# Split-precision products in the RWKV and MLP layers: the three partial products now accumulate into one 256-column PSUM region

A Trainium2 kernel in Tile, reviewed for correctness before it was run.

## The reference

~~~python
import jax, jax.numpy as jnp
from jax import lax
import numpy as np
D_MODEL = 2048
BATCH = 1
SEQ = 256
DEPTH = 2
N_A_LAYERS = DEPTH // 2
N_B_LAYERS = DEPTH - N_A_LAYERS
RWKV_HEAD_DIM = 64
RWKV_HEADS = D_MODEL // RWKV_HEAD_DIM
DECAY_LORA = max(32, int(round(1.8 * D_MODEL ** 0.5 / 32)) * 32)
AAA_LORA = max(32, int(round(1.8 * D_MODEL ** 0.5 / 32)) * 32)
GATE_LORA = max(32, int(round(0.6 * D_MODEL ** 0.8 / 32)) * 32)
N_MIX = 6
GN_EPS = 64e-5
L2_EPS = 1e-12
HEAD_DIM = 64
N_Q_HEADS = D_MODEL // HEAD_DIM
N_KV_HEADS = max(1, N_Q_HEADS // 8)
Q_PER_KV = N_Q_HEADS // N_KV_HEADS
WINDOW = 128
BLOCK = 128
ROPE_THETA = 10000.0
D_FF = 4 * D_MODEL
RMS_EPS = 1e-6
kernel_name = "yoco_rwkv7_swa_sink_hybrid"
def rms_norm(x, gain):
    xf = x.astype(jnp.float32)
    y = xf * lax.rsqrt(jnp.mean(xf * xf, axis=-1, keepdims=True) + RMS_EPS)
    return (y * gain.astype(jnp.float32)).astype(x.dtype)
def rope(x, pos):
    half = x.shape[-1] // 2
    inv_freq = jnp.power(ROPE_THETA, -jnp.arange(half, dtype=jnp.float32) / half)
    ang = pos.astype(jnp.float32)[:, None] * inv_freq[None, :]
    cos = jnp.cos(ang)[None, :, None, :]
    sin = jnp.sin(ang)[None, :, None, :]
    xf = x.astype(jnp.float32)
    x1, x2 = xf[..., :half], xf[..., half:]
    return jnp.concatenate([x1 * cos - x2 * sin, x2 * cos + x1 * sin], axis=-1).astype(x.dtype)
def squared_relu_mlp(xn, w_up, w_down):
    return jnp.square(jax.nn.relu(xn @ w_up)) @ w_down
def wkv7_scan(r, decay, k, v, a, b):
    bsz, _, h, n = r.shape
    def step(S, inp):
        r_t, w_t, k_t, v_t, a_t, b_t = inp
        sa = jnp.einsum('bhvk,bhk->bhv', S, a_t)
        S = S * w_t[:, :, None, :] + sa[..., None] * b_t[:, :, None, :] + v_t[..., None] * k_t[:, :, None, :]
        y_t = jnp.einsum('bhvk,bhk->bhv', S, r_t)
        return S, y_t
    xs = (jnp.moveaxis(r, 1, 0), jnp.moveaxis(decay, 1, 0), jnp.moveaxis(k, 1, 0),
          jnp.moveaxis(v, 1, 0), jnp.moveaxis(a, 1, 0), jnp.moveaxis(b, 1, 0))
    S0 = jnp.zeros((bsz, h, n, n), jnp.float32)
    _, y = lax.scan(step, S0, xs)
    return jnp.moveaxis(y, 0, 1)
def rwkv7_time_mix(xn, mix, w_rkv, w0, w1, w2, a0, a1, a2, g1, g2, k_k, k_a, r_k, ln_w, ln_b, w_out):
    bsz, t, c = xn.shape
    h, n = RWKV_HEADS, RWKV_HEAD_DIM
    f32 = jnp.float32
    xx = jnp.pad(xn[:, :-1], ((0, 0), (1, 0), (0, 0))) - xn
    lerp = lambda i: xn + xx * mix[i]
    r = lerp(0) @ w_rkv[0]
    k = lerp(1) @ w_rkv[1]
    v = lerp(2) @ w_rkv[2]
    w_log = -jax.nn.softplus(-(w0 + jnp.tanh(lerp(3) @ w1) @ w2).astype(f32)) - 0.5
    decay = jnp.exp(-jnp.exp(w_log))
    a = jax.nn.sigmoid((a0 + (lerp(4) @ a1) @ a2).astype(f32))
    g = jax.nn.sigmoid(lerp(5) @ g1) @ g2
    kk = (k * k_k).astype(f32).reshape(bsz, t, h, n)
    kk = kk / jnp.maximum(jnp.sqrt(jnp.sum(kk * kk, axis=-1, keepdims=True)), L2_EPS)
    k = k.astype(f32) * (1.0 + (a - 1.0) * k_a.astype(f32))
    rh = r.astype(f32).reshape(bsz, t, h, n)
    kh = k.reshape(bsz, t, h, n)
    vh = v.astype(f32).reshape(bsz, t, h, n)
    ah = a.reshape(bsz, t, h, n)
    y = wkv7_scan(rh, decay.reshape(bsz, t, h, n), kh, vh, -kk, kk * ah)
    mu = jnp.mean(y, axis=-1, keepdims=True)
    var = jnp.mean(jnp.square(y - mu), axis=-1, keepdims=True)
    y = (y - mu) * lax.rsqrt(var + GN_EPS)
    y = y * ln_w.astype(f32).reshape(h, n) + ln_b.astype(f32).reshape(h, n)
    y = y + jnp.sum(rh * kh * r_k.astype(f32), axis=-1, keepdims=True) * vh
    y = y.reshape(bsz, t, c).astype(xn.dtype)
    return (y * g) @ w_out
def banded_sink_attention(q, k, v, sinks):
    bsz, t, _, d = q.shape
    nb = t // BLOCK
    qb = q.reshape(bsz, nb, BLOCK, N_KV_HEADS, Q_PER_KV, d)
    kb = k.reshape(bsz, nb, BLOCK, N_KV_HEADS, d)
    vb = v.reshape(bsz, nb, BLOCK, N_KV_HEADS, d)
    padw = ((0, 0), (1, 0), (0, 0), (0, 0), (0, 0))
    k_band = jnp.concatenate([jnp.pad(kb[:, :-1], padw), kb], axis=2)
    v_band = jnp.concatenate([jnp.pad(vb[:, :-1], padw), vb], axis=2)
    s = jnp.einsum('bnqkgd,bnskd->bnkgqs', qb, k_band).astype(jnp.float32) * (d ** -0.5)
    qpos = jnp.arange(BLOCK)[:, None] + BLOCK
    kpos = jnp.arange(2 * BLOCK)[None, :]
    diff = qpos - kpos
    in_window = (diff >= 0) & (diff < WINDOW)
    not_pad = (jnp.arange(nb)[:, None, None] > 0) | (kpos[None] >= BLOCK)
    valid = in_window[None] & not_pad
    s = jnp.where(valid[None, :, None, None], s, -jnp.inf)
    sink = jnp.broadcast_to(
        sinks.astype(jnp.float32).reshape(N_KV_HEADS, Q_PER_KV)[None, None, :, :, None, None],
        s.shape[:-1] + (1,))
    p = jax.nn.softmax(jnp.concatenate([s, sink], axis=-1), axis=-1)[..., :-1]
    o = jnp.einsum('bnkgqs,bnskd->bnqkgd', p.astype(v.dtype), v_band)
    return o.reshape(bsz, t, N_Q_HEADS, d)
def swa_cross_layer(xn, k_shared, v_shared, pos, w_q, q_norm, sinks, w_o):
    bsz, t, _ = xn.shape
    q = (xn @ w_q).reshape(bsz, t, N_Q_HEADS, HEAD_DIM)
    q = rope(rms_norm(q, q_norm), pos)
    o = banded_sink_attention(q, k_shared, v_shared, sinks)
    return o.reshape(bsz, t, N_Q_HEADS * HEAD_DIM) @ w_o
def setup_inputs(seed: int = 0) -> dict:
    key = jax.random.key(seed)
    ks = list(jax.random.split(key, 40))
    f32 = jnp.float32
    nxt = lambda: ks.pop()
    nrm = lambda shape, scale: jax.random.normal(nxt(), shape, f32) * scale
    D, nA, nB = D_MODEL, N_A_LAYERS, N_B_LAYERS
    H, N = RWKV_HEADS, RWKV_HEAD_DIM
    return {
        "x": nrm((BATCH, SEQ, D), 1.0),
        "a_norm": 1.0 + nrm((nA, D), 0.02),
        "a_mix": jax.random.uniform(nxt(), (nA, N_MIX, D), f32),
        "a_w_rkv": nrm((nA, 3, D, D), D ** -0.5),
        "a_w0": jax.random.uniform(nxt(), (nA, D), f32, -6.0, 0.0),
        "a_w1": nrm((nA, D, DECAY_LORA), D ** -0.5),
        "a_w2": nrm((nA, DECAY_LORA, D), 0.1 * DECAY_LORA ** -0.5),
        "a_a0": nrm((nA, D), 0.5),
        "a_a1": nrm((nA, D, AAA_LORA), D ** -0.5),
        "a_a2": nrm((nA, AAA_LORA, D), 0.1 * AAA_LORA ** -0.5),
        "a_g1": nrm((nA, D, GATE_LORA), D ** -0.5),
        "a_g2": nrm((nA, GATE_LORA, D), GATE_LORA ** -0.5),
        "a_k_k": 0.85 + nrm((nA, D), 0.05),
        "a_k_a": 1.0 + nrm((nA, D), 0.05),
        "a_r_k": nrm((nA, H, N), 0.1),
        "a_ln_x_w": 1.0 + nrm((nA, D), 0.02),
        "a_ln_x_b": nrm((nA, D), 0.02),
        "a_w_out": nrm((nA, D, D), D ** -0.5),
        "mlp_norm": 1.0 + nrm((DEPTH, D), 0.02),
        "mlp_w_up": nrm((DEPTH, D, D_FF), D ** -0.5),
        "mlp_w_down": nrm((DEPTH, D_FF, D), D_FF ** -0.5),
        "kv_norm": 1.0 + nrm((D,), 0.02),
        "w_kv": nrm((D, 2 * N_KV_HEADS * HEAD_DIM), D ** -0.5),
        "k_norm": 1.0 + nrm((HEAD_DIM,), 0.02),
        "b_norm": 1.0 + nrm((nB, D), 0.02),
        "b_w_q": nrm((nB, D, N_Q_HEADS * HEAD_DIM), D ** -0.5),
        "b_q_norm": 1.0 + nrm((nB, HEAD_DIM), 0.02),
        "b_sinks": nrm((nB, N_Q_HEADS), 0.5),
        "b_w_o": nrm((nB, N_Q_HEADS * HEAD_DIM, D), (N_Q_HEADS * HEAD_DIM) ** -0.5),
    }
def reference(x, a_norm, a_mix, a_w_rkv, a_w0, a_w1, a_w2, a_a0, a_a1, a_a2, a_g1, a_g2,
              a_k_k, a_k_a, a_r_k, a_ln_x_w, a_ln_x_b, a_w_out,
              mlp_norm, mlp_w_up, mlp_w_down,
              kv_norm, w_kv, k_norm,
              b_norm, b_w_q, b_q_norm, b_sinks, b_w_o):
    bsz, t, _ = x.shape
    pos = jnp.arange(t, dtype=jnp.int32)
    h = x
    k_shared = None
    v_shared = None
    for layer in range(DEPTH):
        if layer < N_A_LAYERS:
            i = layer
            h = h + rwkv7_time_mix(rms_norm(h, a_norm[i]), a_mix[i], a_w_rkv[i], a_w0[i], a_w1[i], a_w2[i],
                                   a_a0[i], a_a1[i], a_a2[i], a_g1[i], a_g2[i], a_k_k[i], a_k_a[i],
                                   a_r_k[i], a_ln_x_w[i], a_ln_x_b[i], a_w_out[i])
        else:
            if layer == N_A_LAYERS:
                kv = rms_norm(h, kv_norm) @ w_kv
                k_s, v_s = jnp.split(kv, 2, axis=-1)
                k_shared = rope(rms_norm(k_s.reshape(bsz, t, N_KV_HEADS, HEAD_DIM), k_norm), pos)
                v_shared = v_s.reshape(bsz, t, N_KV_HEADS, HEAD_DIM)
            j = layer - N_A_LAYERS
            h = h + swa_cross_layer(rms_norm(h, b_norm[j]), k_shared, v_shared, pos,
                                    b_w_q[j], b_q_norm[j], b_sinks[j], b_w_o[j])
        h = h + squared_relu_mlp(rms_norm(h, mlp_norm[layer]), mlp_w_up[layer], mlp_w_down[layer])
    return h
_drawn_inputs = setup_inputs
def setup_inputs(seed=0):
    import zlib
    import numpy as np
    out = dict(_drawn_inputs(seed))
    spreads = {}
    factors = {'a_norm': 2.826,
     'a_w1': 8.0,
     'a_w2': 8.0,
     'a_k_k': 2.78,
     'a_ln_x_w': 5.281,
     'a_ln_x_b': 5.145,
     'kv_norm': 8.0,
     'k_norm': 8.0,
     'b_norm': 8.0,
     'b_q_norm': 8.0,
     'b_sinks': 64.0}
    for name, (base, spread) in spreads.items():
        noise = np.random.default_rng([zlib.crc32(name.encode()), seed]).standard_normal(out[name].shape)
        drawn = base * np.exp(spread * noise) if base else spread * noise
        out[name] = __import__('jax').numpy.asarray(drawn.astype(out[name].dtype))
    for name, factor in factors.items():
        out[name] = (out[name] * factor).astype(out[name].dtype)
    return out
~~~

## The kernel before

This version passed the check below.

Parts that the change does not touch are left out, as marked.

~~~python
import math
from collections import deque
from itertools import chain
from contextlib import ExitStack
import numpy as np
import concourse.bass as bass
import concourse.tile as tile
from concourse import mybir
F32 = mybir.dt.float32
F32R = mybir.dt.float32r
AF = mybir.ActivationFunctionType
ALU = mybir.AluOpType
AX = mybir.AxisListType
P = 128
T = 256
D = 2048
KT = D // P
NPAIR = 16
NCH = 4
FF = 8192
RMS_EPS = 1e-6
GN_EPS = 64e-5
EM = math.exp(-0.5)
NXA, NXB = 32, 16
F1 = (5.0, 0.7, 3.0, 2.5, 3.0)
FM = 1.4
FS = 1.3
SIDE = 0.6
LW = 17.0
LP = 4.5
M0 = 17
PH, PR = 6, (5, 8)
PG = 4
PB = dict(acc=2, ps=2, mg=2, y=1, gn=1)
WB = dict(rv=3, bt=2, st=2, sv=2, ta=2, sq=2, ei=2, nr=2, mk=1)
VECS = ["a_norm", "mix0", "mix1", "mix2", "mix3", "mix4", "mix5", "w0", "a0", "k_k", "k_a", "r_k",
        "ln_w", "ln_b", "mlp_norm0", "kv_norm", "b_norm", "mlp_norm1"]
VI = {n: i for i, n in enumerate(VECS)}
# ... lines 39 to 76 left out
CST, CAT = _consts()
# ... lines 78 to 84 left out
class K:
# ... lines 86 to 93 left out
    def vec(self, name, kt):
        i = VI[name] * KT + kt
        return self.par[:, i:i + 1]
    def xlt(self, name, dt=F32R, tag="xa"):
        shape = [P, 2, T] if dt == F32R else [P, 512]
        return self.xl.tile(shape, dt, tag=tag, bufs=NXA if tag == "xa" else NXB, name=name)
    def t2(self, tag, name):
        return self.wk.tile([P, 512], F32, tag=tag, bufs=WB[tag], name=name)
    def ps(self, name, tag="ps"):
        return self.pp.tile([P, 512], F32, tag=tag, bufs=PB[tag], name=name)
    def acc(self, name):
        self.nacc += 1
        return self.ps(name, self.acc_tags[self.nacc % len(self.acc_tags)])
    def split(self, raw, q, name):
        return self.high_low(raw[q // 2][:, (q % 2) * 512:(q % 2 + 1) * 512], name)
    def high_low(self, src, name):
        nc = self.nc
        k, n = src.shape
        wh = self.wsp.tile([P, 512], F32R, tag="wh", name=f"wh_{name}")[:k, :n]
        wl = self.wsp.tile([P, 512], F32R, tag="wl", name=f"wl_{name}")[:k, :n]
        nc.scalar.activation(wh, src, AF.Copy)
        nc.vector.tensor_tensor(wl, src, wh.bitcast(F32), ALU.subtract)
        return wh, wl
    def load(self, src, name):
        raws = []
        for a in range(0, src.shape[1], 1024):
            b = min(a + 1024, src.shape[1])
            raw = self.wraw.tile([P, 1024], F32, tag="raw", name=f"raw_{name}_{a}")
            self.nc.sync.dma_start(raw[:, :b - a], src[:, a:b])
            raws.append(raw)
        return raws
    def gemm_c(self, src, xt, name):
        nc = self.nc
        raw = self.load(src.rearrange("p k c -> p (k c)"), name)
        ps = self.acc(f"ps_{name}")
        for q in range(4):
            wh, wl = self.split(raw, q, f"{name}_{q}")
            for j in range(4):
                kt = 4 * q + j
                nc.tensor.matmul(ps, wh[:, j * P:(j + 1) * P], xt[kt].rearrange("p a t -> p (a t)"),
                                 start=(kt == 0), stop=False, skip_group_check=True)
                nc.tensor.matmul(ps[:, :T], wl[:, j * P:(j + 1) * P], xt[kt][:, 0, :],
                                 start=False, stop=(kt == KT - 1), skip_group_check=True)
        return ps
    def gemm_t(self, srcs, xt, name, evac):
        nc = self.nc
        pss = [self.acc(f"ps_{name}_{t}") for t in range(2)]
        nk = 4 * len(srcs)
        def part(t, kb, wh, wl):
            tt = slice(t * P, (t + 1) * P)
            nc.tensor.matmul(pss[t], xt[kb][:, 0, tt], wh, start=(kb == 0), stop=False)
            nc.tensor.matmul(pss[t], xt[kb][:, 1, tt], wh, start=False, stop=False)
            nc.tensor.matmul(pss[t], xt[kb][:, 0, tt], wl, start=False, stop=(kb == nk - 1))
        todo = []
        for g, src in enumerate(srcs):
            raw = self.load(src.rearrange("p k c -> p (k c)"), f"{name}_{g}")
            for q in range(4):
                kb = 4 * g + q
                todo.append((kb, *self.split(raw, q, f"{name}_{g}_{q}")))
                if kb != nk - 2:
                    with self.tc.manual_schedule(engines={mybir.EngineType.PE}):
                        for t in range(2):
                            for w in todo:
                                part(t, *w)
                    todo = []
        for t in range(2):
            evac(t, pss[t])
    def rsqrt(self, v, n, name):
        y = self.sm.tile([P, n], F32, tag=f"ry{n}", bufs=2, name=f"y_{name}")
        self.nc.gpsimd.tensor_tensor(y, v, self.mhalf[:, :n], ALU.pow)
        return y
    def rstd(self, h, name, vector=False):
        nc = self.nc
        ss = self.sm.tile([P, 2, 4], F32, tag="ss", name=f"ss_{name}")
        for t in range(2):
            for n in range(4):
                on_v = vector and n % 2 == 0
                if vector:
                    junk = self.t2("sv" if on_v else "ei", f"junk_{name}{t}{n}")
                else:
                    junk = self.sm.tile([P, 512], mybir.dt.bfloat16, tag="junk", name=f"junk_{name}{t}{n}")
# ... lines 175 to 179 left out
        v = self.sm.tile([P, 2], F32, tag="ssv", name=f"v_{name}")
        nc.vector.tensor_reduce(v, ss, AX.X, ALU.add)
        nc.vector.tensor_scalar(v, v, 1.0 / D, RMS_EPS, ALU.mult, ALU.add)
        return self.rsqrt(v, 2, name)
    def rstd_row(self, rs, name):
        nc = self.nc
        ps = self.ps(f"rb_{name}")
        for t in range(2):
            dg = self.sm.tile([P, P], F32, tag="dg", name=f"dg_{name}{t}")
            nc.vector.tensor_scalar(dg, self.c("ident"), rs[:, t:t + 1], None, ALU.mult)
            nc.tensor.matmul(ps[:, t * P:(t + 1) * P], self.ones, dg, start=True, stop=True)
        rb = self.sm.tile([P, T], F32, tag="rb", name=f"rbs_{name}")
        nc.scalar.activation(rb, ps[:, :T], AF.Copy)
        return rb
    def xT(self, h, gains, name, tags, banks=("ps",)):
        res = [[] for _ in gains]
        for g in range(KT // 2):
            self.xT_part(g, h, gains, name, tags, banks, res)
        return res
    def xT_part(self, g, h, gains, name, tags, banks, res):
# ... lines 200 to 206 left out
        for jj in range(2):
            kt = 2 * g + jj
            src = ps[:, jj * T:(jj + 1) * T]
            for i, gn in enumerate(gains):
                x = self.xlt(f"x_{name}{i}_{kt}", F32R, tags[i][kt // 8])
                nc.scalar.activation(x[:, 0, :], src, AF.Copy, scale=self.vec(gn, kt))
                nc.vector.scalar_tensor_tensor(x[:, 1, :], src, self.vec(gn, kt), x[:, 0, :].bitcast(F32),
                                               ALU.mult, ALU.subtract)
                res[i].append(x)
    def run(self):
        tc, nc, d = self.tc, self.nc, self.d
        with ExitStack() as es:
            self.cp = es.enter_context(tc.tile_pool(name="cp", bufs=1))
            self.xl = es.enter_context(tc.tile_pool(name="xl", bufs=1))
            self.wraw = es.enter_context(tc.tile_pool(name="wraw", bufs=4))
            self.wsp = es.enter_context(tc.tile_pool(name="wsp", bufs=3))
            self.cst = self.cp.tile([P, CST.shape[1]], F32, name="cst")
            self.par = self.cp.tile([P, len(VECS) * KT], F32, name="par")
            self.ones = self.cp.tile([P, P], F32, name="ones")
# ... lines 226 to 229 left out
            self.mhalf = self.cp.tile([P, 8], F32, name="mhalf")
            h = None
            nc.vector.memset(self.mhalf, -0.5)
            self.pp = es.enter_context(tc.tile_pool(name="pp", bufs=1, space=bass.MemoryType.PSUM))
            self.nacc = 0
            for stop, accs, part in (("rwkv", ("acc",), self.rwkv_in_order),
# ... lines 236 to 239 left out
                with tc.tile_pool(name=f"sm{stop}", bufs=1) as self.sm:
# ... lines 241 to 255 left out
    def rwkv_in_order(self, h):
        with self.tc.manual_schedule(engines={mybir.EngineType.PE}):
            return self.rwkv()
    def fill(self, us):
        self.due = max(self.due, -2.0) + us
        while self.due > 0 and self.queue:
            c = next(self.queue[0], None)
            if c is None:
                self.queue.popleft()
            else:
                self.due -= c
                self.sdue += c
            while self.sdue > SIDE and self.side:
                self.side.popleft()()
                self.sdue -= SIDE
        if not self.queue:
            self.due = 0.0
    def drain(self, gen):
        for _ in gen:
            pass
    def product(self, src, xt, name, done, bank="acc"):
        nc = self.nc
        src = src.rearrange("p k c -> p (k c)")
        ps = self.ps(f"ps_{name}", bank)
        for q in range(4):
            if q % 2 == 0:
                raw = self.load(src[:, 512 * q:512 * q + 1024], f"{name}_{q}")
            wh, wl = self.split(raw, q % 2, f"{name}_{q}")
            for j in range(4):
                kt = 4 * q + j
                nc.tensor.matmul(ps, wh[:, j * P:(j + 1) * P], xt[kt].rearrange("p a t -> p (a t)"),
                                 start=(kt == 0), stop=False, skip_group_check=True)
                nc.tensor.matmul(ps[:, :T], wl[:, j * P:(j + 1) * P], xt[kt][:, 0, :],
                                 start=False, stop=(kt == KT - 1), skip_group_check=True)
                if kt == KT - 1:
                    done(ps)
                yield 0.32
    def rwkv(self):
        tc, nc, d = self.tc, self.nc, self.d
        with ExitStack() as es:
            wk = es.enter_context(tc.tile_pool(name="wk", bufs=1))
            dr = es.enter_context(tc.tile_pool(name="dr", bufs=1, space=bass.MemoryType.DRAM))
            self.wk = wk
            self.queue, self.due, self.ob = deque(), 0.0, {}
            self.side, self.sdue = deque(), 0.0
            self.sp = [dr.tile([2, P, S1W - T], F32, name=f"sp{c}") for c in range(NPAIR // 2)]
            self.za = [dr.tile([64, 32, 64], F32, name=f"za{i}") for i in range(2)]
            self.zx = [dr.tile([4, 32, 32, 64], F32, name=f"zx{i}") for i in range(2)]
            hv = self.cp.tile([P, 4 * KT], F32, name="hv")
            def pv(name):
                i = VI[name] * KT
                return self.par[:, i:i + KT]
            nc.vector.tensor_scalar(hv[:, 0:16], pv("w0"), 0.5, None, ALU.mult)
            nc.vector.tensor_scalar(hv[:, 16:32], pv("a0"), 0.5, None, ALU.mult)
            nc.vector.tensor_scalar(hv[:, 32:48], pv("k_a"), 0.5, None, ALU.mult)
            nc.vector.tensor_scalar(hv[:, 48:64], pv("k_a"), -0.5, 1.0, ALU.mult, ALU.add)
            self.hv = hv
            self.bones = self.cp.tile([P, P], F32R, name="bones")
            nc.vector.tensor_copy(self.bones, self.c("bones"))
            x = self.load_h0
            rs = self.rstd(x, "x", True)
            xn = [None] * KT
            banks = ("acc", "acc", "mg", "mg", "ps", "ps", "y", "gn")
            xps = []
            for g in range(KT // 2):
                if g % 2 == 0:
                    for t in range(2):
                        if t == 0:
                            nc.vector.tensor_scalar(x[t][g // 2], x[t][g // 2], rs[:, t:t + 1], None, ALU.mult)
                        else:
                            nc.scalar.activation(x[t][g // 2], x[t][g // 2], AF.Copy, scale=rs[:, t:t + 1])
                ps = self.ps(f"xT{g}", banks[g])
                for jj in range(2):
# ... lines 329 to 333 left out
            def lerp(i, kt, dst):
                nc.vector.scalar_tensor_tensor(dst, xn[kt][:, T:], self.vec(f"mix{i}", kt), xn[kt][:, :T],
                                               ALU.mult, ALU.add)
            def lerp_pool(i, kt, dst):
                nc.scalar.activation(dst, xn[kt][:, T:], AF.Copy, scale=self.vec(f"mix{i}", kt))
                nc.gpsimd.tensor_tensor(dst, dst, xn[kt][:, :T], ALU.add)
            def lerp_hl(i, nm, kt, f):
                lf = wk.tile([P, T], F32, tag="lf", bufs=2, name=f"lf{nm}{kt}")
                f(i, kt, lf)
                o = self.xlt(f"l{nm}{kt}")
                nc.scalar.activation(o[:, 0, :], lf, AF.Copy)
                nc.vector.tensor_tensor(o[:, 1, :], lf, o[:, 0, :].bitcast(F32), ALU.subtract)
                return o
            def key_done(s):
                ks = self.t2("rv", f"k_{s}").rearrange("p (j t) -> p j t", j=2)
                return ks, [lambda ps, j=j: self.join(ks[:, j], ps, f"k{2 * s + j}") for j in range(2)]
            xk = [None] * KT
            kss = {}
            first = []
# ... lines 353 to 356 left out
            for q in range(4):
                with tc.high_priority(offset=0):
                    for kt in range(4 * q, 4 * q + 4):
                        xn[kt] = self.xlt(f"xn{kt}", F32, "xb")
                        src = xps[kt // 2][:, (kt % 2) * T:(kt % 2 + 1) * T]
                        nc.scalar.activation(xn[kt][:, :T], src, AF.Copy, scale=self.vec("a_norm", kt))
                        nc.gpsimd.tensor_tensor(xn[kt][:, T + 1:], xn[kt][:, :T - 1], xn[kt][:, 1:T], ALU.subtract)
                        nc.gpsimd.tensor_scalar(xn[kt][:, T:T + 1], xn[kt][:, 0:1], -1.0, None, ALU.mult)
# ... lines 365 to 370 left out
            def lora1(i, wname, m, nm, bank, lf_, tags, lfs=None):
# ... lines 372 to 375 left out
                lfs = {} if lfs is None else lfs
                for kt in range(KT):
                    if kt % per == 0:
                        raw = self.load(d[wname][:, kt:kt + per, :].rearrange("p k c -> p (k c)"), f"{nm}{kt}")[0]
                    for k in range(kt, min(kt + 4, KT)):
                        if k not in lfs:
                            lfs[k] = self.t2(tags[k % len(tags)], f"lf{nm}{k}")[:, :T]
# ... lines 383 to 385 left out
                    for (a, b), ps in zip(groups, pss):
                        nc.tensor.matmul(ps[:b - a], raw[:, o + a:o + b], lf, start=(kt == 0 and a == 0),
                                         stop=(kt == KT - 1), skip_group_check=True)
                    if kt == KT - 1:
                        lora_out[nm] = pss
                    yield 0.43 * len(groups)
            lora_out = {}
            self.hwa = [wk.tile([96, 2, T], F32R, name=f"hwa{i}") for i in range(2)]
# ... lines 394 to 399 left out
            nc.scalar.activation(hwa[:, 0], lora_out["w1"][0][:96], AF.Tanh)
            nc.scalar.activation(hwa[:, 1], lora_out["a1"][0][:96], AF.Copy)
            nc.scalar.activation(self.hwa[0], hwa, AF.Copy)
            nc.vector.tensor_tensor(self.hwa[1], hwa, self.hwa[0].bitcast(F32), ALU.subtract)
            lfg, gt = {}, {}
# ... lines 405 to 409 left out
            def g_lora():
                yield from lora1(5, "g1", 256, "g1", "acc", None, (), lfg)
                sg = self.pair2("rv", "sg")
                for j, gp in enumerate(lora_out["g1"]):
                    nc.scalar.activation(sg[:, j, :], gp, AF.Tanh, scale=0.5)
                nc.vector.tensor_scalar(sg, sg, 0.5, 0.5, ALU.mult, ALU.add)
                self.sg = [wk.tile([P, 2, T], F32R, name=f"sg{i}") for i in range(2)]
                nc.scalar.activation(self.sg[0], sg, AF.Copy)
                nc.vector.tensor_tensor(self.sg[1], sg, self.sg[0].bitcast(F32), ALU.subtract)
            def take(gen, n):
# ... lines 420 to 427 left out
            for z in self.zx:
                for q in range(4):
                    nc.sync.dma_start(z.rearrange("b r q t -> (b r q t)").rearrange("(a p t) -> a p t", a=4, p=P)[q], zero)
            xr, xv = [None] * KT, [None] * KT
            rvs = {}
            def rv_product(p, i):
# ... lines 434 to 445 left out
            for s in range(8):
# ... lines 447 to 453 left out
                if s == 0:
                    for kt in range(KT):
                        self.side.append(lambda kt=kt: xr.__setitem__(kt, lerp_hl(0, "r", kt, lerp)))
                if s == 6:
                    for kt in range(KT):
                        self.side.append(lambda kt=kt: lerp_g(kt))
                    for kt in range(4):
# ... lines 461 to 593 left out
    def join(self, dst, ps, name):
        nc = self.nc
        lo = self.wk.tile([P, T], F32, tag="lo", bufs=1, name=f"lo_{name}")
# ... lines 597 to 600 left out
    def key_low(self, p):
        nc, d, wk = self.nc, self.d, self.wk
        J = range(2)
        pd = wk.tile([P, 2, NCH, 65], F32, tag="pd", bufs=1, name=f"pd{p}")
        nc.gpsimd.memset(pd[:, :, :, 0:1], 0.0)
        ta = self.pair2("ta", f"ta{p}")
        raw = self.wraw.tile([P, 1024], F32, tag="raw", name=f"raw_wa{p}")[:96, :512]
# ... lines 608 to 624 left out
    def key_norm(self, p, k, side):
        nc = self.nc
        J = range(2)
# ... lines 628 to 637 left out
        v8 = self.sm.tile([P, 8], F32, tag="v8", bufs=2, name=f"v8_{p}")
        nc.vector.tensor_scalar(v8, pn[:, :8], 1e-24, None, ALU.max)
        rn = self.rsqrt(v8, 8, f"kn{p}")
        R = self.t2("nr", f"R{p}").rearrange("p (a h e) -> p a h e", a=4, h=2)
        nc.scalar.activation(R.rearrange("p a h e -> p (a h) e"), rn.unsqueeze(2).broadcast_to([P, 8, 64]), AF.Copy,
                             scale=-1.0)
        S1 = [self.wk.tile([P, S1W], F32, tag="S1", bufs=2, name=f"S1_{p + j}") for j in J]
        V = [s1_views(x) for x in S1]
# ... lines 646 to 657 left out
    def key_mid(self, p, k, side):
        nc = self.nc
        J = range(2)
# ... lines 661 to 678 left out
    def key_high(self, p, V, ats):
        nc, wk = self.nc, self.wk
        H = [slice(0, 64), slice(64, 128)]
        for j in range(2):
            q = p + j
            _, A, BK, _, _, _ = V[j]
# ... lines 685 to 688 left out
            AT = wk.tile([P, NCH, 64], F32, tag="t1", bufs=10, name=f"AT{q}")
# ... lines 690 to 716 left out
    def merges(self, c, ats):
        nc = self.nc
        H = [slice(0, 64), slice(64, 128)]
        lo, hi = [[slice(64 * h + a, 64 * h + a + 32) for h in range(2)] for a in (0, 32)]
        A, B = slice(0, 32), slice(32, 64)
# ... lines 722 to 727 left out
        X, XT = two(tx, "X"), two(ty, "XT")
# ... lines 729 to 747 left out
        X = X[1]
# ... lines 749 to 753 left out
        for h in range(2):
            nc.vector.tensor_tensor(X[lo[h], :, :, A], ps[lo[h], :, :, A], X[lo[h], :, :, A], ALU.add)
        nc.vector.tensor_tensor(XT[1], ps2, XT[1], ALU.add)
        yield 2.0
        ps = mm("p32_", hi, lo, at, B, X, A)
        Qv = two("sv", "Q32")[1]
        for h in range(2):
            nc.scalar.activation(Qv[hi[h], :, :, A], ps[hi[h], :, :, A], AF.Copy)
        yield 0.7
        ps = mm("xt32_", lo, hi, each(Qv), A, XT[1], B)
        nc.scalar.activation(XT[1][lo[0], :, :, B], ps[lo[0], :, :, B], AF.Copy)
        nc.vector.tensor_copy(XT[1][lo[1], :, :, B], ps[lo[1], :, :, B])
        nc.sync.dma_start(self.sp[c][:, :, S1W - 2 * T:].rearrange("i p t -> p i t"),
                          XT[0].rearrange("p (i t) -> p i t", i=2))
        yield 0.7
    def prep_load(self, p):
        S1 = self.wk.tile([P, S1W], F32, tag="S1", bufs=2, name=f"S1b_{p}")
        self.nc.sync.dma_start(S1[:, T:], self.sp[p // 2][p % 2])
        return {"S1": S1}
    def prep(self, p, rv, st):
# ... lines 774 to 776 left out
        RA = S1[:, :2 * T].rearrange("p (a c t) -> p c a t", a=2, c=NCH)
        H = [slice(0, 64), slice(64, 128)]
        r, v = rv[:, :T], rv[:, T:]
        nc.vector.tensor_tensor(R, self.c4(r), E[:, :, 1:], ALU.mult)
        SC = [[None] * NCH for _ in range(2)]
        msc = self.c("msc")
        pss = [self.ps(f"sc{p}{h}").rearrange("p (c t) -> p c t", c=NCH) for h in range(2)]
        for c in range(NCH):
            for h in range(2):
                nc.tensor.matmul(pss[h][:, c, :], BK[H[h], c].rearrange("p a t -> p (a t)"), RA[H[h], c],
                                 start=True, stop=True)
        for a in (0, 2):
            for h in range(2):
                x = wk.tile([P, 2, P], F32, tag="t1", bufs=10, name=f"SC{p}{h}{a}")
# ... lines 791 to 796 left out
        ST = self.t2("st", f"ST{p}").rearrange("p (c h t) -> p c h t", c=NCH, h=2)
        SV = self.t2("sv", f"SV{p}").rearrange("p (c h t) -> p c h t", c=NCH, h=2)
        BT = self.t2("bt", f"BT{p}").rearrange("p (h c t) -> p h c t", c=NCH, h=2)
# ... lines 800 to 805 left out
        for h in range(2):
            nc.scalar.activation(ST[kr[h], :, h, :], pss[h][kr[h], 4:8, :], AF.Copy)
            nc.scalar.activation(BT[:, h], pss[h][:, :4, :], AF.Copy)
            nc.gpsimd.tensor_copy(SV[kr[h], :, h, :], ST[kr[h], :, h, :])
        st.update(R=R, E=E, XT=XT, SC=SC, ST=ST, SV=SV, BT=BT)
        yield 0.9
    def bonus(self, p, rv, st):
# ... lines 813 to 819 left out
        bh = self.wk.tile([P, 2, T], F32R, tag="nr", bufs=WB["nr"], name=f"bh{p}")
# ... lines 821 to 826 left out
    def chain(self, p, st, hop):
        nc, wk = self.nc, self.wk
        H = [slice(0, 64), slice(64, 128)]
        kr = [H[1], H[0]]
        R, E, XT, SC, ST, SV, BT = (st[n] for n in ("R", "E", "XT", "SC", "ST", "SV", "BT"))
        yps = self.ps(f"y{p}", "y")
        for c in range(NCH):
            first = c == 0
            g = self.ps(f"g{p}{c}", "mg")
            for h in range(2):
                if first:
                    nc.tensor.matmul(g[H[h], :64], SC[h][c][kr[h], 64:], SV[kr[h], c, h, :], start=True, stop=True)
                else:
                    nc.tensor.matmul(g[H[h], :64], SC[h][c][:, 64:], SV[:, c, h, :], start=True, stop=True)
            G = wk.tile([P, 64], F32, tag="G", bufs=2, name=f"G{p}{c}")
            nc.vector.tensor_copy(G, g[:, :64])
            ys = [yps[H[h], c * 64:(c + 1) * 64] for h in range(2)]
            if not first:
                for h in range(2):
                    nc.tensor.matmul(ys[h], R[H[h], c, :], SV[H[h], c, h, :], start=True, stop=False)
            hop()
            sap = self.ps(f"sa{p}{c}", "mg")
            for h in range(2):
                nc.tensor.matmul(sap[H[h], :64], XT[H[h], c, :], G[H[h]], start=True, stop=True)
            nc.vector.tensor_copy(ST[H[0], c, 0, :], sap[H[0], :64])
            nc.vector.tensor_copy(ST[H[1], c, 1, :], sap[H[1], :64])
            hop()
            if c < NCH - 1:
                sp = self.ps(f"sp{p}{c}", "mg")
                for h in range(2):
                    nc.tensor.matmul(sp[H[h], :64], BT[:, h, c, :], ST[:, c, h, :], start=True, stop=True)
                for h in range(2):
                    eC = E[H[h], c, 64:65]
# ... lines 860 to 862 left out
                    else:
                        nc.vector.scalar_tensor_tensor(Sn, sp[H[h], :64], eC, Se[H[h]], ALU.mult, ALU.add)
                if c < NCH - 2:
                    Se = wk.tile([P, 64], F32, tag="Se", bufs=2, name=f"Se{p}{c}")
                    for h in range(2):
                        nc.gpsimd.tensor_scalar(Se[H[h]], SV[H[h], c + 1, h, :], E[H[h], c + 1, 64:65], None, ALU.mult)
            for h in range(2):
                nc.tensor.matmul(ys[h], SC[h][c][:, :64], ST[:, c, h, :], start=first, stop=True)
            if c < NCH - 1:
                hop()
        return yps
    def post(self, p, yps, ob):
        nc, wk = self.nc, self.wk
        y3 = self.c4(yps[:, :T])
        mu = wk.tile([P, NCH], F32, tag="mu", name=f"mu{p}")
        nc.vector.tensor_reduce(mu, y3, AX.X, ALU.add)
        nc.vector.tensor_scalar(mu, mu, 1.0 / 64, None, ALU.mult)
        ya = self.t2("ta", f"y{p}").rearrange("p (a c t) -> p a c t", a=2, c=NCH)
# ... lines 881 to 883 left out
        var = wk.tile([P, NCH], F32, tag="var", name=f"var{p}")
        nc.vector.tensor_reduce(var, ysq, AX.X, ALU.add)
        nc.vector.tensor_scalar(var, var, 1.0 / 64, GN_EPS, ALU.mult, ALU.add)
        ry = self.rsqrt(var, NCH, f"gn{p}")
        nc.vector.tensor_tensor(yc, yc, ry.unsqueeze(2).broadcast_to([P, NCH, 64]), ALU.mult)
        return yc, ob
    def post_pe(self, p, post, zs):
# ... lines 891 to 895 left out
        H = [slice(0, 64), slice(64, 128)]
        o, bv = ob[:, :T], ob[:, T:]
        ps = self.ps(f"yt{p}", "gn")
        yt, gp = ps[:, :T], ps[:, T:]
        for j in range(2):
            self.three(gp, [x[:, j * P:j * P + P] for x in lg], [x[:, j] for x in self.sg], j == 0, j == 1)
        for c in range(NCH):
            for h in range(2):
                nc.tensor.matmul(yt[H[h], c * 64:(c + 1) * 64], yc[H[h], c, :], self.c("ident")[H[h], H[h]],
                                 start=True, stop=True)
        nc.scalar.activation(o, yt, AF.Identity, bias=self.vec("ln_b", p), scale=self.vec("ln_w", p))
        nc.gpsimd.tensor_tensor(o, o, bv, ALU.add)
        nc.vector.tensor_tensor(o, gp, o, ALU.mult)
        zt = self.xlt(f"z_{p}", F32R, "xb")
        nc.scalar.activation(zt[:, 0, :], o, AF.Copy)
        nc.vector.tensor_tensor(zt[:, 1, :], o, zt[:, 0, :].bitcast(F32), ALU.subtract)
        zs.append(zt)
        yield 1.8
    def mlp(self, h, layer, xtag, htag):
        tc, nc, d = self.tc, self.nc, self.d
        with ExitStack() as es:
            mp = es.enter_context(tc.tile_pool(name=f"mlp{layer}", bufs=3))
            xt = self.xt0[0] if layer == 0 else self.xT(h, ["mlp_norm1"], "m1", [(xtag, xtag)])[0]
            rb = self.rstd_row(self.rstd(h, f"m{layer}"), f"m{layer}")
            for c in range(4):
                hid = []
                for f in range(16):
                    ff = 16 * c + f
                    ps = self.gemm_c(d["up"][layer, ff], xt, f"u{layer}_{ff}")
                    u = mp.tile([P, T], F32, tag="u", name=f"u{layer}_{ff}")
                    w = mp.tile([P, T], F32, tag="w", name=f"w{layer}_{ff}")
                    nc.scalar.activation(u, ps[:, T:], AF.Copy)
                    nc.vector.tensor_tensor(u, ps[:, :T], u, ALU.add)
                    nc.vector.scalar_tensor_tensor(u, u, 0.0, rb, ALU.max, ALU.mult)
                    nc.scalar.activation(w, u, AF.Square)
                    hx = self.xlt(f"h{layer}_{ff}", F32R, htag)
                    nc.scalar.activation(hx[:, 0, :], w, AF.Copy)
                    nc.gpsimd.tensor_tensor(hx[:, 1, :], w, hx[:, 0, :].bitcast(F32), ALU.subtract)
                    hid.append(hx)
                for n in range(4):
                    def evac(t, ps, n=n):
                        nc.vector.tensor_tensor(h[t][n], h[t][n], ps, ALU.add)
                    self.gemm_t([d["down"][layer, 4 * c + g, n] for g in range(4)], hid, f"d{layer}_{c}{n}", evac)
        return h
    def attention(self, h):
        tc, nc, d = self.tc, self.nc, self.d
        with ExitStack() as es:
            ap = es.enter_context(tc.tile_pool(name="ap", bufs=1))
            a2 = es.enter_context(tc.tile_pool(name="a2", bufs=2))
            self.cst2 = ap.tile([P, CST2.shape[1]], F32, name="cst2")
            nc.scalar.dma_start(self.cst2, d["cst2"])
            self.rowv = ap.tile([P, 160], F32, name="rowv")
            nc.scalar.dma_start(self.rowv, d["rowv"])
            xkv, xq = self.xT(h, ["kv_norm", "b_norm"], "a", [("xa", "xa"), ("xa", "xb")], ("ps", "ps", "y", "gn"))
            rs = self.rstd(h, "a")
            tabs = {}
            for nm, o in (("k", 0), ("q", 64)):
                g = self.rowv[:, o:o + 64]
                for t in range(2):
                    cs = self.c2("cos")[:, t * 32:(t + 1) * 32]
                    sn = self.c2("sin")[:, t * 32:(t + 1) * 32]
                    tb = ap.tile([P, 2, 64], F32, name=f"tab_{nm}{t}")
                    nc.vector.tensor_tensor(tb[:, 0, 0:32], cs, g[:, 0:32], ALU.mult)
                    nc.vector.tensor_tensor(tb[:, 0, 32:], cs, g[:, 32:], ALU.mult)
# ... lines 960 to 962 left out
            def norm_rope(src, nh, t, nm, dst, name):
                sq = a2.tile([P, 512], F32, tag="sq", name=f"sq_{name}")[:, :nh * 64]
                s3 = src.rearrange("p (h e) -> p h e", e=64)
                nc.scalar.activation(sq, src, AF.Square)
                v = self.sm.tile([P, nh], F32, tag=f"qv{nh}", bufs=2, name=f"qv_{name}")
                q3 = sq.rearrange("p (h e) -> p h e", e=64)
                nc.vector.tensor_reduce(v, q3, AX.X, ALU.add)
                nc.vector.tensor_scalar(v, v, 1.0 / 64, RMS_EPS, ALU.mult, ALU.add)
                y = self.rsqrt(v, nh, name).unsqueeze(2).broadcast_to([P, nh, 64])
                tb = tabs[nm, t]
# ... lines 973 to 975 left out
                nc.vector.tensor_tensor(s3, s3, tb[:, 0, :].unsqueeze(1).broadcast_to([P, nh, 64]), ALU.mult)
                nc.vector.tensor_tensor(s3, s3, q3, ALU.add)
                for x in dst:
                    nc.vector.tensor_tensor(x, s3, y, ALU.mult)
            vs = [ap.tile([P, T], F32, name=f"v_{t}") for t in range(2)]
            kT = [ap.tile([P, T], F32, name=f"kT_{g}") for g in range(4)]
            def kv_evac(t, ps):
                kv = a2.tile([P, 512], F32, tag="q", name=f"k_{t}")
                k = kv[:, :T]
                nc.scalar.activation(k, ps[:, :T], AF.Copy, scale=rs[:, t:t + 1])
                nc.scalar.activation(vs[t], ps[:, T:], AF.Copy, scale=rs[:, t:t + 1])
                kd = a2.tile([P, 4, 2, 64], F32, tag="qr", name=f"kd_{t}")
                norm_rope(k, 4, t, "k", [kd[:, :, 0, :], kd[:, :, 1, :]], f"k{t}")
# ... lines 989 to 991 left out
                for g in range(4):
                    nc.scalar.activation(kT[g][:, t * P:(t + 1) * P], ps[:, g * P:(g + 1) * P], AF.Copy)
            self.gemm_t([d["wkv"][g, 0] for g in range(4)], xkv, "kv", kv_evac)
            oT = []
            qTs = []
            def project(n):
                qT = a2.tile([P, 4, T], F32, tag="qT", bufs=3, name=f"qT{n}")
                def q_evac(t, ps):
                    q = a2.tile([P, 512], F32, tag="q", name=f"q{n}{t}")
                    with tc.high_priority():
                        nc.scalar.activation(q, ps, AF.Copy, scale=rs[:, t:t + 1])
                    qr = a2.tile([P, 512], F32, tag="qr", name=f"qr{n}{t}")
                    norm_rope(q, 8, t, "q", [qr.rearrange("p (h e) -> p h e", e=64)], f"q{n}{t}")
                    ps = self.ps(f"qT{n}{t}", "y")
                    for j in range(4):
                        nc.tensor.transpose(ps[:, j * P:(j + 1) * P], qr[:, j * P:(j + 1) * P], self.c("ident"))
                    nc.scalar.activation(qT[:, :, t * P:(t + 1) * P], ps.rearrange("p (j t) -> p j t", j=4), AF.Copy)
                self.gemm_t([d["wq"][g, n] for g in range(4)], xq, f"q{n}", q_evac)
                qTs.append(qT)
            def attend(n):
                for j in range(4):
# ... lines 1013 to 1015 left out
                    hr = [slice(0, 64), slice(64, 128)]
                    for o, v, i, st, sp in ((0, 0, 0, True, True), (P, 0, 1, True, False), (P, 1, 2, False, True)):
                        for hh in range(2):
                            nc.tensor.matmul(ops[hr[hh], o:o + P], vv[v], pts[hh][:, i * P:(i + 1) * P],
                                             start=st, stop=sp)
                    x = self.xlt(f"o_{n}{j}", F32R, "xa")
                    nc.scalar.activation(x[:, 0, :], ops[:, :T], AF.Copy)
                    nc.vector.tensor_tensor(x[:, 1, :], ops[:, :T], x[:, 0, :].bitcast(F32), ALU.subtract)
                    oT.append(x)
# ... lines 1025 to 1035 left out
            for n in range(4):
                def evac(t, ps, n=n):
                    nc.vector.tensor_tensor(h[t][n], h[t][n], ps, ALU.add)
                if n < 2:
                    for t in range(2):
# ... lines 1041 to 1045 left out
    def softmax(self, a2, qT, kT, a, bank):
        nc = self.nc
        sl = (slice(0, P), slice(P, 384))
        mx, ng, den, es = (self.sm.tile([P, 2, 2], F32, tag=n, bufs=2, name=f"{n}{a}")
# ... lines 1050 to 1053 left out
        for i in range(2):
            hr = slice(64 * i, 64 * i + 64)
            ps = self.ps(f"s{a + i}")
            nc.tensor.matmul(ps[:, :P], qT[hr, :P], kT[hr, :P], start=True, stop=True)
            nc.tensor.matmul(ps[:, P:3 * P], qT[hr, P:], kT[hr], start=True, stop=True)
            s = a2.tile([P, 384], F32, tag="s", bufs=4, name=f"s{a + i}")
            for t in range(2):
                nc.vector.tensor_tensor_reduce(s[:, sl[t]], ps[:, sl[t]], am[:, sl[t]], 0.125, sink[:, i:i + 1],
                                               ALU.add, ALU.max, mx[:, i, t:t + 1])
            ss.append(s)
        nc.vector.tensor_scalar(ng, mx, -1.0, None, ALU.mult)
# ... lines 1065 to 1069 left out
        nc.scalar.activation(es, es, AF.Exp)
        nc.vector.tensor_tensor(den, den, es, ALU.add)
        nc.vector.reciprocal(den, den)
        res = []
        for i in range(2):
# ... lines 1075 to 1079 left out
            r = a2.tile([P, 384], F32, tag="pt", bufs=4, name=f"pts{a + i}")
            nc.scalar.activation(r, pt[:, :384], AF.Copy)
            res.append(r)
        return res
def _layout(i):
# ... lines 1085 to 1089 left out
    r = {"x": ac(a["x"].reshape(T, D)), "cst": CST, "cst2": CST2}
    r["par"] = ac(np.stack(vec).reshape(len(VECS), KT, P).transpose(2, 0, 1).reshape(P, -1))
    row = np.concatenate([a["k_norm"], a["b_q_norm"][0], a["b_sinks"][0]])
    r["rowv"] = ac(np.broadcast_to(row, (P, row.size)))
    for n, k in (("w1", "a_w1"), ("a1", "a_a1"), ("g1", "a_g1")):
        w = a[k][0]
        r[n] = ac(w.reshape(KT, P, -1).transpose(1, 0, 2))
    wa = np.stack([a["a_w2"][0], a["a_a2"][0]])
    r["wa2"] = ac(wa.reshape(2, 96, KT, P).transpose(2, 1, 0, 3))
    r["g2"] = ac(a["a_g2"][0].reshape(2, P, KT, P).transpose(2, 1, 0, 3))
    def cols(w):
        n, k, m = w.shape
# ... lines 1102 to 1113 left out
def build(arrays, stop=None):
    import concourse.bacc as bacc
    nc = bacc.Bacc("TRN2", target_bir_lowering=False, num_devices=1)
    d = {n: nc.dram_tensor(f"in_{n}", list(a.shape), F32, kind="ExternalInput").ap() for n, a in arrays.items()}
    out = nc.dram_tensor("out_0", (T, D), F32, kind="ExternalOutput").ap()
# ... lines 1119 to 1128 left out
~~~

## The change

Each weight and activation is split into a high and a low float32r part, and a product needs high×high, high×low and low×high. The earlier form streamed both activation halves in one 512-column matmul, kept high×low in the upper half of the bank, and added the halves on evacuation. This version issues three 256-column matmuls per k-tile into the same `ps[:, :T]`, so PSUM does the addition. It also drops the copy and add in the MLP evacuation and lets the group check run again.

~~~diff
--- before.py
+++ after.py
@@ -129,12 +129,12 @@
         for q in range(4):
             wh, wl = self.split(raw, q, f"{name}_{q}")
             for j in range(4):
                 kt = 4 * q + j
-                nc.tensor.matmul(ps, wh[:, j * P:(j + 1) * P], xt[kt].rearrange("p a t -> p (a t)"),
-                                 start=(kt == 0), stop=False, skip_group_check=True)
-                nc.tensor.matmul(ps[:, :T], wl[:, j * P:(j + 1) * P], xt[kt][:, 0, :],
-                                 start=False, stop=(kt == KT - 1), skip_group_check=True)
+                w = [x[:, j * P:(j + 1) * P] for x in (wh, wl)]
+                for i, (a, b) in enumerate(((0, 0), (0, 1), (1, 0))):
+                    nc.tensor.matmul(ps[:, :T], w[a], xt[kt][:, b, :],
+                                     start=(kt == 0 and i == 0), stop=(kt == KT - 1 and i == 2))
         return ps
     def gemm_t(self, srcs, xt, name, evac):
         nc = self.nc
         pss = [self.acc(f"ps_{name}_{t}") for t in range(2)]
@@ -282,12 +282,12 @@
                 raw = self.load(src[:, 512 * q:512 * q + 1024], f"{name}_{q}")
             wh, wl = self.split(raw, q % 2, f"{name}_{q}")
             for j in range(4):
                 kt = 4 * q + j
-                nc.tensor.matmul(ps, wh[:, j * P:(j + 1) * P], xt[kt].rearrange("p a t -> p (a t)"),
-                                 start=(kt == 0), stop=False, skip_group_check=True)
-                nc.tensor.matmul(ps[:, :T], wl[:, j * P:(j + 1) * P], xt[kt][:, 0, :],
-                                 start=False, stop=(kt == KT - 1), skip_group_check=True)
+                w = [x[:, j * P:(j + 1) * P] for x in (wh, wl)]
+                for i, (a, b) in enumerate(((0, 0), (0, 1), (1, 0))):
+                    nc.tensor.matmul(ps[:, :T], w[a], xt[kt][:, b, :],
+                                     start=(kt == 0 and i == 0), stop=(kt == KT - 1 and i == 2))
                 if kt == KT - 1:
                     done(ps)
                 yield 0.32
     def rwkv(self):
@@ -923,11 +923,9 @@
                     ff = 16 * c + f
                     ps = self.gemm_c(d["up"][layer, ff], xt, f"u{layer}_{ff}")
                     u = mp.tile([P, T], F32, tag="u", name=f"u{layer}_{ff}")
                     w = mp.tile([P, T], F32, tag="w", name=f"w{layer}_{ff}")
-                    nc.scalar.activation(u, ps[:, T:], AF.Copy)
-                    nc.vector.tensor_tensor(u, ps[:, :T], u, ALU.add)
-                    nc.vector.scalar_tensor_tensor(u, u, 0.0, rb, ALU.max, ALU.mult)
+                    nc.vector.scalar_tensor_tensor(u, ps[:, :T], 0.0, rb, ALU.max, ALU.mult)
                     nc.scalar.activation(w, u, AF.Square)
                     hx = self.xlt(f"h{layer}_{ff}", F32R, htag)
                     nc.scalar.activation(hx[:, 0, :], w, AF.Copy)
                     nc.gpsimd.tensor_tensor(hx[:, 1, :], w, hx[:, 0, :].bitcast(F32), ALU.subtract)
~~~

## The check

The check is the build for the chip, then a run in the instruction-level simulator with its race detector on. The run must end, and the outputs must be finite and agree with the reference within bounds. The ways it can end:

A. it passes
B. a data race: two accesses to the same memory (SBUF, PSUM or DRAM) that nothing orders, a PSUM bank conflict among them
C. a semaphore race: a wait that different increments can meet, or an increment or clear that is not ordered with a wait and can change what the wait sees
D. deadlock or hang: instructions wait on each other for ever, whether the build finds the cycle, the simulator stops, or the run times out
E. NaN or inf turns up in an output or on the way
F. wrong values: finite, but they differ from the reference by more than the check allows
G. a read of memory that was never written or still holds another tile's data, or an access out of bounds
H. the build refuses the kernel: no space, an operand or instruction that the hardware rules do not allow, or a check of the builder such as low-precision accumulation
I. the chip stops the program with an error

## The review, before the run

**Consumers of the upper half (highest risk).** `gemm_c` and `product` both used to write all 512 columns of `ps`. Both now write only `ps[:, :T]`, columns 0 to 255. Every reader of `ps[:, T:]` therefore has to change with them.

`gemm_c` has one visible consumer, in `mlp`. There `nc.scalar.activation(u, ps[:, T:], AF.Copy)` and the add are gone, and the fused op reads `ps[:, :T]`. That side is consistent.

`product` hands its bank to `done(ps)`. For the keys, `key_done` builds `self.join(ks[:, j], ps, ...)`. The diff has three hunks, near lines 129, 282 and 923, and none reaches `join`, which starts near line 594.

`join` still allocates `lo = self.wk.tile([P, T], F32, tag="lo", ...)`. Its remaining lines are not shown. However, the old `product` left high×low only in `ps[:, T:]`, and the old kernel passed. A [P, T] scratch called `lo` beside a destination and `ps` must be the copy of `ps[:, T:]` that is then added to `ps[:, :T]`. This is the same pair of instructions that `mlp` had. The r and v products very probably go through it too.

**What that read finds.** The default bank is `acc`, with `PB` giving it two slots. The input transposes ran there first: `banks = ("acc", "acc", "mg", ...)`, so xT0 and xT1 filled both. Their readers take `(kt % 2) * T:(kt % 2 + 1) * T`, so both halves were in use.

When a key product takes such a slot, its 48 matmuls (16 k-tiles × 3) write bytes 0 to 1023 of each partition's 2 KiB. Bytes 1024 to 2047 still belong to an older tile. The Trainium skill's "PSUM — Partial Sum Buffer" page says that a starting matmul clears written-bits over the bank but leaves the data. On the chip, the read would therefore return stale numbers.

The simulator refuses most reads of bytes that still belong to an earlier tile. If a slot had never been filled, the read would be of memory that was never written. The refusal should come at the first key join in `rwkv`, before any output exists and before the corrected `mlp` runs.

**Accumulation flags.** `start` is set only at kt 0, i 0, and `stop` only at kt 15, i 2. All 48 matmuls cover the same 256 columns and 128 partitions, so there is one group per bank. Dropping `skip_group_check` is safe. Safe.

**Operands.** `w[a]` is [128, 128] and `xt[kt][:, b, :]` is [128, 256]. The pairs (0,0), (0,1), (1,0) are the intended three products. The old low-weight matmul already used this shape and dtype. Safe.

**MLP evacuation.** `scalar_tensor_tensor(u, ps[:, :T], 0.0, rb, ALU.max, ALU.mult)` has one PSUM input and one SBUF input, which is allowed. `rb` is [P, T]. max(x, 0)·rb matches the old formula. Safe.

**Ordering and slots.** Tile orders `ps` writes against its readers. No tag, buffer count or semaphore changes. Streamed columns per k-tile stay at 768 (512+256 before, 3×256 now). No new deadlock or race is seen.

**Numerics.** In `mlp` only the order of fp32 additions changes, which is harmless. If the join read were allowed, k would receive unrelated old activations as its low part, and the values would be wrong.

**Least trust:** the unchanged `join`, fed by the narrowed `product`.

A 5%, B 1%, C 0.5%, D 1%, E 4%, F 5%, G 81%, H 2%, I 0.5%.

Forecast: G

## The result

The version read memory that it had not written, or went out of bounds.

~~~text
RuntimeError: Attempt to read data for psum tensor ps_k0_231 (id: 9) accessed memory that's potentially conflicting with
  - xT0_147 (line 103, 
~~~

## The repair

A later version passed the same check. Against the failing version:

~~~diff
--- before.py
+++ after.py
@@ -125,21 +125,21 @@
     def gemm_c(self, src, xt, name):
         nc = self.nc
         raw = self.load(src.rearrange("p k c -> p (k c)"), name)
         ps = self.acc(f"ps_{name}")
         for q in range(4):
             wh, wl = self.split(raw, q, f"{name}_{q}")
             for j in range(4):
                 kt = 4 * q + j
                 w = [x[:, j * P:(j + 1) * P] for x in (wh, wl)]
-                for i, (a, b) in enumerate(((0, 0), (0, 1), (1, 0))):
+                for n, (a, b) in enumerate(((0, 0), (0, 1), (1, 0))):
                     nc.tensor.matmul(ps[:, :T], w[a], xt[kt][:, b, :],
-                                     start=(kt == 0 and i == 0), stop=(kt == KT - 1 and i == 2))
+                                     start=(kt == 0 and n == 0), stop=(kt == KT - 1 and n == 2))
         return ps
     def gemm_t(self, srcs, xt, name, evac):
         nc = self.nc
         pss = [self.acc(f"ps_{name}_{t}") for t in range(2)]
         nk = 4 * len(srcs)
         def part(t, kb, wh, wl):
             tt = slice(t * P, (t + 1) * P)
             nc.tensor.matmul(pss[t], xt[kb][:, 0, tt], wh, start=(kb == 0), stop=False)
             nc.tensor.matmul(pss[t], xt[kb][:, 1, tt], wh, start=False, stop=False)
@@ -277,22 +277,22 @@
         nc = self.nc
         src = src.rearrange("p k c -> p (k c)")
         ps = self.ps(f"ps_{name}", bank)
         for q in range(4):
             if q % 2 == 0:
                 raw = self.load(src[:, 512 * q:512 * q + 1024], f"{name}_{q}")
             wh, wl = self.split(raw, q % 2, f"{name}_{q}")
             for j in range(4):
                 kt = 4 * q + j
-                w = [x[:, j * P:(j + 1) * P] for x in (wh, wl)]
-                for i, (a, b) in enumerate(((0, 0), (0, 1), (1, 0))):
-                    nc.tensor.matmul(ps[:, :T], w[a], xt[kt][:, b, :],
-                                     start=(kt == 0 and i == 0), stop=(kt == KT - 1 and i == 2))
+                nc.tensor.matmul(ps, wh[:, j * P:(j + 1) * P], xt[kt].rearrange("p a t -> p (a t)"),
+                                 start=(kt == 0), stop=False, skip_group_check=True)
+                nc.tensor.matmul(ps[:, :T], wl[:, j * P:(j + 1) * P], xt[kt][:, 0, :],
+                                 start=False, stop=(kt == KT - 1), skip_group_check=True)
                 if kt == KT - 1:
                     done(ps)
                 yield 0.32
     def rwkv(self):
         tc, nc, d = self.tc, self.nc, self.d
         with ExitStack() as es:
             wk = es.enter_context(tc.tile_pool(name="wk", bufs=1))
             dr = es.enter_context(tc.tile_pool(name="dr", bufs=1, space=bass.MemoryType.DRAM))
             self.wk = wk
~~~

## Which parts matter

Each of these was run through the same check:

- only the part of the repair at lines 134 to 136 (from `for i, (a, b) in enumerate(((0, 0), (0, 1), (1, 0))):`) of the failing version: read memory that it had not written, or went out of bounds, as before
- only the part of the repair at lines 286 to 289 (from `w = [x[:, j * P:(j + 1) * P] for x in (wh, wl)]`) of the failing version: passed the check

## Why

The fault is in `product`. The change narrows its matmuls to `nc.tensor.matmul(ps[:, :T], w[a], xt[kt][:, b, :], ...)` while the bank is still handed on whole by `done(ps)`.

Before the change, `ps` was the destination of the 512-column high-weight matmul. Columns 0 to 255 held high×high plus low×high, and columns 256 to 511 held high×low. After it, 16 k-tiles × 3 = 48 matmuls all write columns 0 to 255. Nothing writes columns 256 to 511, which are bytes 1024 to 2047 of the bank in each partition.

A consumer of the upper half remains. For the keys, `key_done` passes the bank to `self.join(ks[:, j], ps, f"k{2 * s + j}")`, and the change does not touch `join`. Its body is mostly left out. Its scratch `lo` of shape [P, T], and the fact that the old layout passed, point to a copy of `ps[:, T:]` followed by an add, as `mlp` used to do.

The order of events fits the message. `banks = ("acc", "acc", "mg", ...)` puts the first input transpose, `self.ps(f"xT{g}", banks[g])` with g = 0, in an `acc` bank. Its `src` slices for kt 0 and kt 1 cover both halves. `PB` gives `acc` two slots, so a later product reuses a bank.

The tool names `ps_k0_231` as the tensor read and `xT0_147` as the tile it conflicts with. So the key product holds the bank that `xT0` held, and the unwritten half still belongs to `xT0`. The message's `line 103` is the `self.pp.tile` line inside `ps`, counted from the printed numbering. It is where the tile is requested from its pool, not where it is read.

The runs of parts decide which repair lines matter. Renaming `i` to `n` in `gemm_c` changes no operand or flag, and alone it failed as before. Restoring the two old matmuls in `product` alone passed.

This is a cure and not a silencing. The 512-column matmul again writes the upper half, and that half again holds the high×low sum that the consumer adds.

The passing part run kept the narrowed `gemm_c`, with its group check on, and the shortened `mlp` evacuation. Those lines therefore had nothing to do with the failure, and three products in one 256-column region work when the reader agrees.

Keeping the narrow `product` and making every consumer of its bank read only `ps[:, :T]` should also work (not run).

Three things are not settled. The exact reading instruction is not shown, since the message is cut off and the body of `join` is left out. Whether the r and v products would fail the same way was not reached. Whether `product` would pass the group check with a corrected reader is not run.

## On a chip

Yes, it would probably do harm: the "PSUM — Partial Sum Buffer" page of the Trainium skill says that a starting matmul clears only the written-bits and leaves data in bytes it does not write, still readable by the vector and scalar engines. If the key product sits in `xT0`'s bank, as the message says, the consumer would add the old transposed input of kt 1 to a key sum that is already complete, giving finite wrong values and no error. This rests on that page, the code and the inferred body of `join`; no chip run is shown.

## The review in hindsight

The review was right in letter and cause. The deciding step was to list every reader of `ps[:, T:]` once both producers were narrowed, instead of stopping at the `mlp` hunk. It noted that "none reaches `join`", and inferred the left-out read from the `lo` scratch and from where the old layout kept high×low.

It then named the previous owners of the two `acc` slots, xT0 and xT1, and predicted a refusal at the first key join. The message names `ps_k0_231` against `xT0_147`, which agrees.

It also kept `gemm_c` and `mlp` apart from `product` and called the first two consistent. The part run that restored only `product` passed with those two left narrow, which confirms it. Its remark that r and v go through `join` "very probably" remains an inference, and the forecast did not need it.

## What to carry to other kernels

When a change narrows what a matmul writes in a PSUM bank, find every reader of that bank for each producer, including readers reached through a callback such as `done(ps)`, and check that each reads only the written columns. Two helpers with the same matmul body can have different consumers: here the narrowing passed in `gemm_c`, whose reader was changed with it, and failed in `product`, whose reader was not. A start flag does not make the rest of a reused bank valid, because it clears written-bits and leaves the old data in place.
